# A change to a kernel

A Trainium2 kernel in Tile. Each change is traced through the code before it is run; then its result is given, and at the end why.

## The inputs

From the reference program:

~~~python
D_MODEL = 1024
BATCH = 1
SEQ = 1024
DEPTH = 2
DEC_BATCH = 8
DEC_SEQ = 8
PAST_LEN = 512
PAGE_SIZE = 128
N_META = 16
N_A_LAYERS = DEPTH // 2
N_B_LAYERS = DEPTH - N_A_LAYERS
H_A = 8
DK_A = D_MODEL // (2 * H_A)
DV_A = D_MODEL // H_A
CHUNK_A = 64
GATE_CAP = 15.0
H_B = 16
DH_B = D_MODEL // H_B
Q_BLOCK = 128
D_FF = -(-8 * D_MODEL // (3 * 256)) * 256
EPS = 1e-6
kernel_name = 'fox_mlstm_yoco_step'
_drawn_inputs = setup_inputs
def setup_inputs(seed: int = 0) -> dict:
    key = jax.random.key(seed)
    ks = jax.random.split(key, 32)
    f32 = jnp.float32
    n_pages = PAST_LEN // PAGE_SIZE
    n_phys = (DEC_BATCH * n_pages * 5) // 4
    HK, HV, HD = H_A * DK_A, H_A * DV_A, H_B * DH_B
    def nrm(k, shape, scale=1.0):
        return jax.random.normal(k, shape, f32) * scale
    def gain(k, shape):
        return 1.0 + 0.05 * jax.random.normal(k, shape, f32)
    page_table = jax.random.permutation(ks[8], n_phys)[:DEC_BATCH * n_pages].reshape(DEC_BATCH, n_pages).astype(jnp.int32)
    return {
        'x_prompt': nrm(ks[0], (BATCH, SEQ, D_MODEL)),
        'x_sample': nrm(ks[1], (DEC_BATCH, DEC_SEQ, D_MODEL)),
        'state_C': nrm(ks[2], (N_A_LAYERS, DEC_BATCH, H_A, DK_A, DV_A), 0.5),
        'state_n': nrm(ks[3], (N_A_LAYERS, DEC_BATCH, H_A, DK_A), 0.5),
        'state_m': nrm(ks[4], (N_A_LAYERS, DEC_BATCH, H_A)),
        'cache_k': nrm(ks[5], (n_phys, PAGE_SIZE, H_B, DH_B)),
        'cache_v': nrm(ks[6], (n_phys, PAGE_SIZE, H_B, DH_B)),
        'cache_logf': jax.nn.log_sigmoid(3.0 + nrm(ks[7], (n_phys, PAGE_SIZE, H_B))),
        'page_table': page_table,
        'meta_tokens': nrm(ks[9], (N_META, D_MODEL)),
        'norm_a': gain(ks[10], (N_A_LAYERS, D_MODEL)),
        'w_in_a': nrm(ks[11], (N_A_LAYERS, D_MODEL, 2 * HK + 2 * HV + 2 * H_A), D_MODEL ** -0.5),
        'b_ig_a': nrm(ks[12], (N_A_LAYERS, H_A), 0.5),
        'b_fg_a': 3.0 + nrm(ks[13], (N_A_LAYERS, H_A), 0.5),
        'mh_norm_a': gain(ks[14], (N_A_LAYERS, H_A, DV_A)),
        'w_out_a': nrm(ks[15], (N_A_LAYERS, HV, D_MODEL), HV ** -0.5),
        'norm_kv': gain(ks[16], (D_MODEL,)),
        'w_kvf': nrm(ks[17], (D_MODEL, 2 * HD + H_B), D_MODEL ** -0.5),
        'b_fg_b': 3.0 + nrm(ks[18], (H_B,), 0.5),
        'k_norm_b': gain(ks[19], (DH_B,)),
        'norm_b': gain(ks[20], (N_B_LAYERS, D_MODEL)),
        'w_qo_b': nrm(ks[21], (N_B_LAYERS, D_MODEL, HD + D_MODEL), D_MODEL ** -0.5),
        'q_norm_b': gain(ks[22], (N_B_LAYERS, DH_B)),
        'w_out_b': nrm(ks[23], (N_B_LAYERS, HD, D_MODEL), HD ** -0.5),
        'norm_ffn': gain(ks[24], (DEPTH, D_MODEL)),
        'w_gate_up': nrm(ks[25], (DEPTH, D_MODEL, 2 * D_FF), D_MODEL ** -0.5),
        'w_down': nrm(ks[26], (DEPTH, D_FF, D_MODEL), D_FF ** -0.5),
        'norm_final': gain(ks[27], (D_MODEL,)),
    }
def setup_inputs(seed=0):
    import zlib
    import numpy as np
    out = dict(_drawn_inputs(seed))
    spreads = {}
    factors = {'cache_logf': 2.945, 'norm_b': 8.0, 'q_norm_b': 8.0}
    for name, (base, spread) in spreads.items():
        noise = np.random.default_rng([zlib.crc32(name.encode()), seed]).standard_normal(out[name].shape)
        drawn = base * np.exp(spread * noise) if base else spread * noise
        out[name] = __import__('jax').numpy.asarray(drawn.astype(out[name].dtype))
    for name, factor in factors.items():
        out[name] = (out[name] * factor).astype(out[name].dtype)
    return out
~~~

## The kernel

This version passes the check below. Parts that the changes do not touch are left out, as marked.

~~~python
from contextlib import ExitStack
import concourse.bass as bass
import concourse.tile as tile
from concourse import mybir
from concourse.masks import make_identity
F32 = mybir.dt.float32
F32R = mybir.dt.float32r
I32 = mybir.dt.int32
AF = mybir.ActivationFunctionType
ALU = mybir.AluOpType
AX = mybir.AxisListType
PSUM = bass.MemoryType.PSUM
DRAM = bass.MemoryType.DRAM
P = 128
D = 1024
KT = D // P
# ... lines 17 to 23 left out
TT = [(0, T0)] + [(T0 + P * i, T0 + P * (i + 1)) for i in range(SEQ // P)]
NT = len(TT)
GRP = [(0, 1, 2), (3, 4, 5), (6, 7, 8)]
TS = [(TT[g[0]][0], TT[g[-1]][1]) for g in GRP]
SL = max(b - a for a, b in TS)
HA, DK, DV = 8, 64, 128
HB, DH = 16, 64
DFF = 2816
NF = DFF // P
PAGE, NPG = 128, 4
PAST = PAGE * NPG
# ... lines 35 to 37 left out
G_A, G_F, G_KV, G_B, G_FIN, G_MH = 0, 8, 24, 32, 40, 48
NG = 56
LOW = (7, 8, 9, 6)
BLOCKS = ((17, 15, 18, 10), (8, 2, 9, 13), (12, 1, 5, 4), (14, 0, 11, 7), (6, 3))
SAME = {16: 4, 19: 14}
STAGED = (15, 18, 10, 2, 9, 13, 12, 1, 5, 4, 6, 14, 0, 11)
SINGLE = {17: (1, 1), 8: (0, 0), 7: (1, 3), 3: (0, 2)}
SUMS = ((10, (0, 1), (0, 2), -1), (13, 10, (1, 1), -1), (15, 13, (1, 2), 1), (18, (0, 0), (1, 1), 1),
        (2, (0, 0), (1, 0), -1), (9, 2, (1, 3), 1), (12, (1, 0), (1, 3), -1), (1, 10, 12, 1),
        ((5, 4), 1), (11, 9, (0, 3), -1), (0, (0, 1), (1, 1), -1), ((6, 14), 0))
# ... lines 48 to 71 stand in the diff
        (15, 1, ((1, 1, -1),), None, True), (0, -1, ((1, 2, -1),), (1, 2), False),
        (6, 1, ((1, 2, 1),), None, True), (7, -1, ((0, 2, -1),), (0, 2), False))
class PairWeights:
    def __init__(self, net, w, slots, H):
        self.net, self.w, self.H, self.slots = net, w, H, slots
        self.both = [(slots[2 + g], slots[LOW[g]]) for g in range(4)]
        self.at = {r: (g, i) for g, b in enumerate(BLOCKS) for i, r in enumerate(b)}
    def raw(self, x, f, k, n=1):
        at, o = (self.slots[f], 0) if x < 2 else (self.H[x % 2], f * KT * P)
        o += k * 2 * P
        return at[:, o : o + n * 2 * P]
    def load(self, x):
        c0 = x % 2 * DFF + x // 2 * 2 * P
        for f in range(2):
            self.net.nc.sync.dma_start(self.raw(x, f, 0, 4).rearrange("p (k n) -> p k n", k=KT),
# ... lines 87 to 91 left out
    def place(self, r, n=1, low=True):
        g, i = self.at[r]
        return self.both[g][low][:, i * 2 * P : (i + n) * 2 * P]
# ... lines 95 to 104 left out
    def sums(self, x, part=slice(None)):
# ... lines 106 to 114 left out
    def split(self, x, g):
        runs = []
        for r in BLOCKS[g]:
            at = self.staged(r) if r in STAGED else None
            if at and runs and runs[-1][2] and runs[-1][2][0] is at[0] and runs[-1][2][1] + runs[-1][1] == at[1]:
                runs[-1][1] += 1
            else:
                runs.append([r, 1, at])
        for r, n, _ in runs:
            src = self.source(x, r, n)
            self.net.split(src, self.place(r, n, False), self.place(r, n))
    def part(self, r):
        return [self.place(SAME.get(r, r), 1, low).rearrange("p (k n) -> p k n", k=2) for low in (False, True)]
class Mix:
    def __init__(self, net, H, g, pp):
        self.net, self.nc, self.H, self.g, self.pp = net, net.nc, H, g, pp
# ... lines 131 to 133 left out
    def add(self, o, a, b, pool=False):
        (self.nc.gpsimd if pool else self.nc.vector).tensor_tensor(out=o, in0=a, in1=b, op=ALU.add)
    def sub(self, o, a, b, pool=False):
        (self.nc.gpsimd if pool else self.nc.vector).tensor_tensor(out=o, in0=a, in1=b, op=ALU.subtract)
# ... lines 138 to 171 left out
    def places(self, at, rs):
# ... lines 173 to 228 left out
class Net:
    def __init__(self, ctx, tc, I, O):
        self.ctx, self.tc, self.nc, self.I, self.O = ctx, tc, tc.nc, I, O
        self.n = 0
    def pool(self, name, bufs=1, **kw):
        if kw.get("space") is not DRAM:
            kw.setdefault("reuse_waits", "tile")
        return self.tc.tile_pool(name=name, bufs=bufs, **kw)
    def uid(self, s):
        self.n += 1
        return f"{s}_{self.n}"
# ... lines 240 to 245 left out
        nc, I = self.nc, self.I
        c = self.ctx.enter_context(self.pool("const"))
        self.dram = self.ctx.enter_context(self.tc.tile_pool(name="scr", bufs=1, space=DRAM))
# ... lines 249 to 270 left out
        self.wp = ctx.enter_context(self.pool(self.uid("wpool"), **(side or {"side": "right"})))
# ... lines 272 to 309 left out
    def split(self, src, hi, lo):
        self.nc.scalar.copy(hi, src)
        self.nc.vector.tensor_tensor(out=lo, in0=src, in1=hi.bitcast(F32), op=ALU.subtract)
# ... lines 313 to 346 left out
    def tm_proj(self, pieces, g, pp, tag, bufs, evac, then=None, halves=None, only=None):
        n = sum(p.shape[1] for p in pieces)
        halves = halves or [self.tm_half(pieces, g, z) for z in range(2)]
        for i, (t0, t1) in enumerate(TT):
            if only is not None and i != only:
                continue
            m = t1 - t0
            ps = pp.tile([P, 512], F32, name=self.uid("tmps"), tag=tag, bufs=bufs)
            for k in range(KT):
                wh, wl = halves[k // 4]
                xh, xl = self.x_tile(i, k)
                self.mm3(ps[:m, :n], xh, xl, wh[:, k % 4, :], wl[:, k % 4, :], k == 0, k == KT - 1)
            evac(i, m, ps)
            if then and i % 3 == 2:
                then(i // 3)
    def add_sq(self, H, t, m, sp, x, late=KT - 1):
        nc = self.nc
        t0, t1 = TS[t]
# ... lines 365 to 373 left out
    def norm_x(self, H, t, g, sp, pp, inplace=False, psum=False):
        nc = self.nc
        t0, t1 = TS[t]
# ... lines 377 to 405 left out
    def run(self):
        nc, tc, I, O, ctx = self.nc, self.tc, self.I, self.O, self.ctx
# ... lines 408 to 410 left out
        self.wmin = 0
        self.slots = None
        self.spare = []
        self.comb = {}
        cy, cb = ExitStack(), ExitStack()
        with ExitStack() as c1:
            self.xp = c1.enter_context(self.pool("x"))
            with ExitStack() as c2:
# ... lines 419 to 423 left out
                H = [v[:, : KT * SL].rearrange("p (k n) -> p k n", k=KT) for v in vt]
# ... lines 425 to 434 left out
                slots[x] = wp.tile([P, n], F32R, name=self.uid("slot"))
# ... lines 436 to 438 left out
            H = [hp.tile([P, KT, SL], F32, name=f"Ht{t}") for t in range(3)]
            self.mlp(H, I["w_out_b"][0], 1, early=(cw, slots, ws))
    def mlp(self, H, w, l, heads=None, cb=None, early=None):
        nc = self.nc
        E = mybir.EngineType
        fixed, order = ExitStack(), ExitStack()
        self.sums = {}
        full = H
        H = [h[:, :, : t1 - t0] for h, (t0, t1) in zip(full, TS)]
        flat = [h.rearrange("p k n -> p (k n)") for h in full]
        with self.pool(self.uid("nsp")) as sp, self.pool(self.uid("npp"), bufs=2, space=PSUM) as pn:
# ... lines 450 to 465 left out
            if cb:
                cw = cb
                wp = cw.enter_context(self.pool(self.uid("slots"), side="right"))
                slots = {x: wp.tile([P, self.wmin], F32 if x < 2 else F32R, name=self.uid("slot")) for x in range(10)}
            else:
                cw, slots, ws = early
                wp = cw.enter_context(self.pool(self.uid("slots"), side="right"))
                for x in (4, 9, 5, 6):
                    slots[x] = wp.tile([P, KT * P], F32R, name=self.uid("slot"))
            with ExitStack() as c:
# ... lines 476 to 478 left out
                wp = c.enter_context(self.pool(self.uid("wo")))
# ... lines 480 to 487 left out
                for m in range(len(ws), KT):
                    cut = lambda a: a[:, : KT * P].rearrange("p (k n) -> p k n", k=KT)
                    if cb:
                        raw = cut(slots[m % 3 - 1]) if m % 3 else wp.tile([P, KT, P], F32, name=self.uid("woraw"), tag="raw", bufs=1)
                    else:
                        raw = cut(slots[1 - m % 2])
# ... lines 494 to 518 left out
                weights = PairWeights(self, self.I["w_gate_up"][l], slots, flat)
                mix = Mix(self, full, G_F + 8 * l, pn)
                pad = lambda: nc.gpsimd.memset(full[0][:, :, TS[0][1] :], 0.0)
                if heads:
# ... lines 523 to 533 left out
                    for t, m in ((0, 3), (1, 0), (1, 1), (0, 4), (1, 2), (0, 5), (1, 3), (0, 6), (1, 4), (0, 7), (1, 5),
# ... lines 535 to 541 left out
                        elif t and m > 4:
                            for _ in range(3):
                                next(run, None)
                    for _ in run:
                        pass
                else:
# ... lines 548 to 550 left out
                    run = mix.zero()
                    weights.load(0)
                    for m in range(KT):
                        unit(1, m, m)
                        next(run, None)
                        if m > 4:
                            next(run, None)
                    for _ in run:
# ... lines 559 to 565 stand in the diff
                    if x != 6:
# ... lines 567 to 572 stand in the diff
                        weights.load(1)
                    if x in (5, 7):
                        weights.plain_split(1, (x - 5) // 2)
                for _ in run:
                    pass
                self.slots = slots
            with cw if not cb else ExitStack():
                def each(t, m, x):
                    if cb or t < 2 or x < KT - 2:
# ... lines 582 to 585 left out
                        if x == KT - 1:
                            nc.vector.tensor_tensor(out=self.sums[t], in0=self.sums[t], in1=self.sq(0)[:, :n], op=ALU.add)
                if cb:
# ... lines 589 to 597 stand in the diff
        setattr(cls, f.__name__, f)
        return f
    return deco
@_add(Net)
def load_x(self, sq, split):
    nc, I = self.nc, self.I
    with self.pool("lx", bufs=2) as lp, self.pool("lxp", bufs=2, space=PSUM) as pp:
# ... lines 605 to 616 left out
            r = lp.tile([P, 2], F32, name="r0", bufs=3)
# ... lines 618 to 635 left out
        for i, (t0, t1) in enumerate(TT):
# ... lines 637 to 656 left out
            ahead = i + (2 if i > 1 else 1)
# ... lines 658 to 688 left out
def phase_a(self, vt):
    nc, I, O = self.nc, self.I, self.O
    E = mybir.EngineType
# ... lines 692 to 696 left out
    with ExitStack() as c3:
# ... lines 698 to 710 left out
        with ExitStack() as cw, self.pool("ppA0", bufs=4, space=PSUM) as pp:
            self.wpools(cw, 3, 4)
            def part(c):
                c0 = 2 * HA * DK + 256 * c
                def evac(i, m, ps):
                    nc.scalar.copy(v(i)[:m, 2 * c : 2 * c + 2, :DV], ps[:m, :256].rearrange("p (h d) -> p h d", h=2))
                    if c == 3:
                        nc.scalar.copy(gates[:m, i, :], ps[:m, 256:272])
                return [w_in[:, c0 : c0 + 256]] + ([w_in[:, 3072:3088]] if c == 3 else []), evac
            with self.tc.manual_schedule(engines={E.PE, E.DVE, E.Activation}):
                cols, evac = part(3)
                held, ahead = [], []
                for i in self.load_x(v(NT - 1)[:, :, :DV], lambda z: held.append(self.tm_half(cols, None, z))):
                    if i > 5 and len(ahead) < 2:
                        ahead.append(self.tm_half(part(0)[0], None, i - 6))
                    if i > 1:
# ... lines 727 to 739 stand in the diff
        self.cache_prep()
        def qk_evict(m, t, ps):
# ... lines 742 to 746 left out
        def qk_out():
            for m in range(8):
                wh, wl = self.load_w([w_in[:, m * P : (m + 1) * P]])
                for t in (0, 1):
                    n = TS[t][1] - TS[t][0]
                    ps = pp.tile([P, 512], F32, name=self.uid("mmA"), tag="mmA")
                    self.fm_cols(ps[:, :n], wh, wl, t)
                    qk_evict(m, t, ps)
                    yield
# ... lines 756 to 768 left out
        def rest_out():
# ... lines 770 to 776 left out
            for x, (_, m, ts, evict) in enumerate(plan):
                wh, wl = ws.pop(0)
# ... lines 779 to 792 left out
        def heads(pp, tag, op, deep):
            ready, behind = [], []
            todo = [(t, h) for t in (0, 1, 2) for h in left[t]]
            def ahead():
# ... lines 797 to 807 left out
            def gate(t):
# ... lines 809 to 814 left out
                part = self.gate_head(t, left[t].pop(0), v, ready.pop(0)[0], pp, tag)
# ... lines 816 to 829 left out
def cache_prep(self):
    nc, I = self.nc, self.I
# ... lines 832 to 834 left out
    with self.pool("cp") as sp, self.pool("cpp", space=PSUM) as pp:
# ... lines 836 to 842 left out
        cs = sp.tile([P, PAST], F32, name="cs")
        lt = sp.tile([P, PAST], F32, name="csl")
        on = sp.tile([P, PAST], F32, name="cso")
# ... lines 846 to 855 left out
def rec_prep(self, kp, gates, rp, pp):
    nc, I, O = self.nc, self.I, self.O
    tm, den, ssq = self.fin
    if True:
# ... lines 860 to 901 left out
        if True:
# ... lines 903 to 956 left out
            for i0, i1 in ((0, 1), (1, 5), (5, NT)):
                ps = pp.tile([P, 4, 104], F32, name=self.uid("tps"), tag="r")
                L = TT[i0][1] - TT[i0][0]
# ... lines 960 to 971 left out
    nc, I, O = self.nc, self.I, self.O
# ... lines 973 to 976 left out
        for _ in range(n):
# ... lines 978 to 983 left out
    E = mybir.EngineType
# ... lines 985 to 987 left out
        r0 = cr.enter_context(self.pool("rec0"))
# ... lines 989 to 1068 left out
def chunk_load(self, i, rp, pp, kp, C, v, qkD, eD, wD, tm, eb=None):
    nc = self.nc
    t0, t1 = TT[i]
    L = t1 - t0
# ... lines 1073 to 1079 left out
    loads = [(qk[:, :, :L], qkD[:, :, t0:t1].rearrange("m p t -> p m t"))]
# ... lines 1081 to 1088 left out
    nc, I = self.nc, self.I
# ... lines 1090 to 1107 left out
def chunk_decay(self, i, R, tm, mask):
    nc = self.nc
    L = TT[i][1] - TT[i][0]
# ... lines 1111 to 1116 left out
def chunk_scores(self, i, R, rp, pp, kp, C, v, qkD, eD, wD, tm, f):
    nc = self.nc
    L = TT[i][1] - TT[i][0]
# ... lines 1120 to 1166 left out
def chunk_out(self, i, R, rp, pp, kp, C, v, qkD, eD, wD, tm, den, ssq, f, sp=None, exp=None):
    nc = self.nc
    L = TT[i][1] - TT[i][0]
    Cp = C[(i + 1) % 2]
    at, qw = R["eb"], R["qw"]
# ... lines 1172 to 1225 left out
def squares(self, i, rp, v, ssq, junk=None):
    L = TT[i][1] - TT[i][0]
# ... lines 1228 to 1232 left out
def first_states(self, R, sp, pp, v, wcS, bm, f):
# ... lines 1234 to 1247 left out
    L = T0
    for y, hx in R["nps"]:
        nc.gpsimd.tensor_copy(v(0)[:L, hx, :DV], y[:L])
    for _ in R["squares"]():
# ... lines 1252 to 1266 left out
def norm_heads(self, t, v, rp):
# ... lines 1268 to 1283 left out
    def part(x, i):
        L = TT[i][1] - TT[i][0]
        nc.vector.tensor_tensor(
            out=v(i)[:L, :, :DV], in0=v(i)[:L, :, :DV], in1=f[:L, x, :].unsqueeze(2).broadcast_to([L, HA, DV]),
            op=ALU.mult)
    parts = [lambda x=x, i=i: part(x, i) for x, i in enumerate(GRP[t])]
    if t == 2:
        self.late = parts
        yield
    for p in parts:
        p()
        yield
@_add(Net)
def gate_head(self, t, h, v, og, pp, tag):
# ... lines 1298 to 1303 left out
        t0, t1 = TT[i]
        nc.tensor.transpose(ps[:, t0 - g0 : t1 - g0], v(i)[: t1 - t0, h, :DV], self.ident[: t1 - t0, : t1 - t0])
    y = og[:, :n]
    nc.vector.scalar_tensor_tensor(out=y, in0=ps[:, :n], scalar=self.gain[:, G_MH + h : G_MH + h + 1], in1=y,
# ... lines 1308 to 1314 stand in the diff
    wd = I["w_down"][l]
    size = [b - a for a, b in TS]
    width = {"s1": 0, "s5": 0, "n10": 0, "n20": 0, "n21": 1}
    hT = {x: self.dram.tile([P, 7, size[x[1] if isinstance(x, tuple) else width.get(x, 2)]], F32, name=self.uid(f"hT{l}"))
          for x in (*{y for z in FIRST.values() for y in z}, *MINUS.values())}
    hT.update({t: self.dram.tile([P, 1, n], F32, name=f"hT{l}_{t}") for t, n in enumerate(size)})
    cg = ExitStack()
    with self.pool(f"fs{l}") as fp, self.pool(f"ffnp{l}", space=PSUM) as pp:
        fs0 = fp.tile([P, SL], F32, name=f"fs{l}")
        fp = cg.enter_context(self.pool(f"ffn{l}"))
        Tx = {x: tuple(fp.tile([P, 4, SL], F32R, name=f"T{l}_{x}{s}") for s in "hl") for x in (2, 1, 4)}
        more = [tuple(fp.tile([P, 2, SL], F32R, name=f"U{l}_{r}{s}") for s in "hl") for r in (9, 6)]
        weights.both.append(tuple(fp.tile([P, 4 * P], F32R, name=f"wl{l}{s}") for s in "hl"))
        col = lambda h, o: flat[h][:, o : o + SL]
        fs = {"s1": (self.ns[:, 0], col(2, 4 * SL)), "c15": (col(0, 6 * SL), col(2, 5 * SL)),
              "s2": (self.ns[:, 1], col(2, 6 * SL)), "e": (fs0, col(2, 7 * SL)), "t4": (col(1, 6 * SL), self.nr),
              "v2": (col(1, 7 * SL), col(0, 7 * SL))}
        turn = {"s2": "v2", "v2": "e", "e": "t4", "t4": "s2"}
        bank = lambda nm, tag: pp.tile([P, 512], F32, name=self.uid(nm), tag=tag, bufs=2 if tag == "f" else 4)
        tt = nc.vector.tensor_tensor
        add = lambda o, i, j: tt(out=o, in0=i, in1=j, op=ALU.add)
        sub = lambda o, i, j: tt(out=o, in0=i, in1=j, op=ALU.subtract)
        keep = {}
        negs = []
# ... lines 1339 to 1345 stand in the diff
                return h_put(o, t, 0)
# ... lines 1347 to 1356 stand in the diff
            n = min(hT[x].shape[2], hT[y].shape[2])
            nc.gpsimd.dma_start(hT[x][:, a:b, :n], hT[y][:, a:b, :n], accum_op=ALU.add)
        class Unit:
            def __init__(u, x):
                u.odd, u.f, u.b, u.c = x % 2, x // 2 * 2, {}, {}
                u.at = {}
                for c in fs:
# ... lines 1364 to 1366 left out
                    u.at[c] = fs[o][x % 2]
            def p(u, r, b):
                n = size[0] if r in PURE else SL
                new = b not in u.b
                if new:
                    u.b[b] = bank(f"m{b}", "f" if b in (1, 3) else "d")
                w, x = weights.part(r), mix.X[r]
# ... lines 1374 to 1377 left out
            def copy(u, c, b, n=SL):
                if c not in u.c:
                    u.c[c] = u.at[c]
                nc.scalar.copy(u.c[c][:, :n], u.b[b][:, :n])
            def mark(u, c, f, i, j, n=SL):
                g = lambda z: (u.b[z] if isinstance(z, int) else u.c[z])[:, :n]
                if c not in u.c:
                    u.c[c] = u.at[c]
                f(u.c[c][:, :n], g(i), g(j))
            def out(u, c, i, t):
# ... lines 1388 to 1394 stand in the diff
            def steps(u, v):
                z = size[0]
                u.p(17, 0)
                u.copy("s1", 0)
# ... lines 1399 to 1401 left out
                u.copy("c15", 2, z)
# ... lines 1403 to 1407 left out
                yield
# ... lines 1409 to 1457 left out
        wide = lambda a: a.rearrange("p k n -> p (k n)")
        steps = []
# ... lines 1460 to 1470 left out
        place = {x: [] for x in ("raw", "wh", "wl", "tmp", "xh", "xl")}
        wraw, wother, wpart, xraw, xpart = {}, {}, {}, {}, {}
        def w_load(e=nc.sync):
# ... lines 1474 to 1481 left out
            def get(t, z, k, j, n, o=0, d=wd):
                z, r = (slice(512 * z, 512 * z + 512), (7 * k + j) * P) if d is wd else (slice(0, 512), j * P)
                e.dma_start(t[:, o : o + n], d[r : r + n * P, z].rearrange("(k p) n -> p k n", p=P))
            js = [j for j in ts if j < 7]
            if js:
                if p in RAW:
                    get(w, *RAW[p], js[0], len(js))
                elif src:
                    wother[i] = place["raw"].pop(0)
                    get(w, *src[0], js[0], len(js))
                    get(wother[i], *src[1], js[0], len(js))
                else:
                    get(w, 0, 0, js[0], len(js), 0, self.comb[l][p])
            if len(js) < len(ts):
                get(w, last[0], 3, 0, 1, len(js))
            return True
        def w_sub(i):
# ... lines 1499 to 1505 stand in the diff
                n = len(steps[i][2])
                wpart[i] = [place[x].pop(0) for x in ("wh", "wl")]
                self.split(wraw[i][:, :n], *(t[:, :n] for t in wpart[i]))
                place["raw"].append(wraw[i])
        def x_load(e=nc.sync):
            i = len(xraw)
            if i == len(steps) or not place["tmp"]:
                return False
            p, _, ts, last, n, *_ = steps[i]
            xraw[i] = place["tmp"].pop(0)
# ... lines 1516 to 1537 left out
        def h_load(t, a, b):
            nc.gpsimd.dma_start(H[t][:, a:b], self.hD[:, a:b, TS[t][0] : TS[t][1]])
# ... lines 1540 to 1544 left out
        spare = ((self.ns[:, 1], fs0), (self.ns[:, 0], self.nr), (self.ns[:, 1], fs0))
        def direct(x, t):
            n, ends = size[t], []
            for f in range(2):
# ... lines 1549 to 1563 left out
                ends.append(evict)
# ... lines 1565 to 1571 left out
        m.sub(y(0, 1), y(0, 1), y(1, 1))
        m.sub(y(1, 1), y(1, 1), y(3, 0))
        m.cast(18, y(0, 1), -1.0)
        m.cast(6, y(1, 1))
        m.root(2)
        for evict in ends:
# ... lines 1578 to 1583 stand in the diff
            if i:
                m.rest_block(2, ks[i - 1])
            if i == 2:
                ends[0]()
        m.rest_block(2, last)
        ends[1]()
# ... lines 1590 to 1595 stand in the diff
        m.sub(y(1, 0), y(1, 0), y(1, 2))
        m.cast(10, y(1, 0))
# ... lines 1598 to 1600 left out
        m.sub(y(0, 0), y(0, 0), y(0, 2))
        m.cast(9, y(0, 0), -1.0)
        m.sub(y(2, 0), y(2, 0), y(1, 2))
        m.cast(13, y(2, 0), -1.0)
        m.rest(10, y(1, 0))
        m.sub(y(2, 2), y(0, 0), y(3, 2))
        m.add(y(3, 2), y(2, 0), y(3, 2))
        m.rest(9, y(0, 0), -1.0)
        m.rest(13, y(2, 0), -1.0)
# ... lines 1610 to 1615 stand in the diff
        m.cast(12, y(2, 1), -1.0)
        m.sub(y(0, 1), y(0, 1), y(1, 2))
        weights.sums(2)
        m.rest(8, y(1, 1))
        m.rest(12, y(2, 1), -1.0)
# ... lines 1621 to 1626 stand in the diff
        ends = direct(1, 2)
        m.cast(17, y(0, 1))
# ... lines 1629 to 1632 left out
        weights.load(3)
        weights.split(2, 1)
        ends[0]()
        m.rest(19, y(3, 1))
        weights.split(2, 4)
        weights.split(2, 2)
        ends[1]()
        weights.sums(3, slice(0, 9))
        u = Unit(2)
        for g, _ in enumerate(u.steps(None)):
            if g == 0:
                weights.split(2, 3)
            if g == 1:
                m.cast(7, y(2, 2), -1.0)
                m.rest(7, y(2, 2), -1.0)
                weights.split(3, 0)
                weights.sums(3, slice(9, None))
                weights.load(4)
            if g == 2:
                weights.split(3, 1)
                m.cast(3, y(3, 2), -1.0)
                m.rest(3, y(3, 2), -1.0)
# ... lines 1655 to 1660 stand in the diff
            for x in range(3, NF - 1):
                u = Unit(x)
                for g, _ in enumerate(u.steps(v)):
                    if g < 3:
                        if g < 2:
                            weights.split(x, 3 + g)
                        weights.split(x + 1, g)
                    if g == 1:
                        weights.sums(x + 1, slice(9, None))
                        if x + 2 < NF:
                            weights.load(x + 2)
                    if g == 2:
                        for y in ACCUMULATE.get(x, ()):
                            h_add(*y)
# ... lines 1675 to 1682 stand in the diff
            u = Unit(NF - 1)
            for g, _ in enumerate(u.steps(v)):
                if g < 2:
                    weights.split(NF - 1, 3 + g)
# ... lines 1687 to 1706 stand in the diff
                return r[-1].rearrange("p k n -> p (k n)")[:, : 2 * SL].rearrange("p (k n) -> p k n", k=2)
            self.ny = ny
# ... lines 1709 to 1717 left out
            for _ in tail:
                pass
# ... lines 1720 to 1727 stand in the diff
                x_load()
            w_sub(2)
# ... lines 1730 to 1737 stand in the diff
                    fin = fin()
                norms = after(t) if after else end(fin, pp, t)
            def evict(ev):
                for m in range(4):
                    for z, t, f in ev:
                        h = H[t][:, 4 * z + m]
                        tt(out=h, in0=h, in1=acc[m][:, : size[t]], op=ALU.add if f > 0 else ALU.subtract)
                for z, t, f in ev:
                    gone[z, t] = gone.get((z, t), 0) + 1
                    if gone[z, t] == sum(e[:2] == (z, t) for d in DOWN for e in d[2]):
                        x0 = 4 * ((1 - z, t) in gone and gone[1 - z, t] < 0)
                        gone[z, t] = -1
                        pend.extend(lambda t=t, m=4 * z + m, x=x0 + m: each(t, m, x) for m in range(4))
                        if x0 and t < 2:
                            pend.append(lambda t=t: ends(t))
            for i, (p, s, ts, last, n, lead, ev) in enumerate(steps):
# ... lines 1754 to 1760 stand in the diff
                            nc.tensor.matmul(acc[m][:, :c], w[a][:, k, m * P : m * P + P], x[b][:, k, :c],
                                             start=lead and k == q == 0, stop=k == len(ts) - 1 and q == 2,
                                             skip_group_check=True)
                for y, r in zip(("wh", "wl", "xh", "xl"), (*w, *x)):
                    place[y].append(r)
                if ev and (len(ts) == 1 or i == len(steps) - 1):
# ... lines 1767 to 1770 left out
                while len(wraw) <= i + 8 and w_load():
                    pass
                while len(xraw) <= i + 8 and x_load():
                    pass
                if ev and len(ts) == 2 and i < len(steps) - 1:
# ... lines 1776 to 1787 stand in the diff
                    if pend:
                        pend.pop(0)()
            if after:
                end(dp, pp, after(2))
            else:
# ... lines 1793 to 1819 stand in the diff
    return g
@_add(Net)
def final(self, H, t, gr, sp, pools):
    nc, O = self.nc, self.O
    pp, pn = pools
# ... lines 1825 to 1830 left out
    tiles = [(x, i, TT[i][0], TT[i][1]) for x, i in enumerate(GRP[t])]
# ... lines 1832 to 1834 left out
    for x, i, t0, t1 in tiles:
        L = t1 - t0
        for g in range(2):
# ... lines 1838 to 1852 left out
            for xx, gg in (((0, 0), (0, 1)) if x == 0 else ((x, g),)):
                _, ii, a, b = tiles[xx]
                L = b - a
# ... lines 1856 to 1865 left out
def first_values(self, fp, pp, norm):
    nc = self.nc
    self.value_scratch()
    halves = self.vhalves
    for t in range(3):
        vs = self.ny(f"vf{t}").rearrange("p k t -> p (k t)").rearrange("p (i d) -> p i d", i=3)
        for x, i in enumerate(GRP[t]):
            m = TT[i][1] - TT[i][0]
            ps = pp.tile([P, 512], F32, name=self.uid("tmps"), tag="f", bufs=2)
            for k in range(KT):
                wh, wl = halves[k // 4]
# ... lines 1877 to 1883 left out
def first_weights(self, z):
# ... lines 1885 to 1893 left out
def value_rows(self, t, i0, cs):
    O = self.O
    n = t.shape[1]
    flat = lambda a: a.rearrange("t h d -> t (h d)")
# ... lines 1898 to 1905 left out
def phase_b(self, ys, w7, cb):
    nc, I, O = self.nc, self.I, self.O
# ... lines 1908 to 1916 left out
    with self.pool("fb", bufs=2) as fp, self.pool("fbp", bufs=2, space=PSUM) as pp:
# ... lines 1918 to 1930 left out
        flat = lambda a: a.rearrange("t h d -> t (h d)")
        for c in (3, 1, 2):
            vs = fp.tile([P, NT, 256], F32, name=f"vst{c}", tag="vst")
            def evac(i, m, ps):
# ... lines 1935 to 1938 left out
            cs = slice(256 * c, 256 * c + 256)
# ... lines 1940 to 1949 left out
        for w, g, gi, dst in ((wkv, G_KV, 0, self.kD), (wqo, G_B, 1, self.qD)):
            gcol = gc[:, gi : gi + 1]
            for c in range(4):
                raw = fp.tile([P, NT, 256], F32, name=self.uid("raw"), tag="raw")
# ... lines 1954 to 1956 left out
                def evac(i, m, ps):
# ... lines 1958 to 1962 left out
                def turn(q, v4, c=c, raw=raw, gi=gi, gcol=gcol, dst=dst):
                    for hp in range(2):
# ... lines 1965 to 1980 left out
                        if q == 0:
                            st = ys[:, f] if gi else fp.tile([P, T0], F32, name=self.uid("bst"), tag="bst")
                            nc.vector.tensor_scalar(out=st, in0=ps[:, :T0], scalar1=gcol, scalar2=None, op0=ALU.mult)
                            if gi == 0:
                                nc.gpsimd.dma_start(self.kS[f], st)
                    if gi == 0:
                        nc.gpsimd.tensor_tensor(out=v4, in0=v4, in1=gn.unsqueeze(1).broadcast_to([P, 12, DH]),
                                                op=ALU.mult)
                    if gi == 0 and q == 2:
                        out_rows(raw, flat(O["p_k"][0]), flat(O["s_k"].rearrange("b t h d -> (b t) h d")),
                                 slice(256 * c, 256 * c + 256))
                def then(q, raw=raw, ss=ss, turn=turn):
# ... lines 1993 to 1995 left out
                    v4 = raw[:, qs, :].rearrange("p i (h d) -> p (i h) d", d=DH)
                    nc.vector.tensor_tensor(out=v4, in0=v4, in1=ss[:, qs, :].rearrange(
                        "p i h -> p (i h)").unsqueeze(2).broadcast_to([P, 12, DH]), op=ALU.mult)
# ... lines 1999 to 2009 stand in the diff
        n = TS[0][1]
        ps = pp.tile([P, 512], F32, name="og0ps", tag="b", bufs=4)
        self.fm_cols(ps[:, :n], *w0, 0)
        behind.pop()()
        for x in range(2):
            s = fp.tile([P, NT, 256], F32, name=f"og0s{x}", tag="vst").rearrange("p i d -> p (i d)")[:, 1900 : 1900 + n]
# ... lines 2016 to 2019 left out
    with self.pool("spp") as sp, self.pool("sp2", bufs=2) as s2, self.pool("gb", bufs=3) as fp, \
            self.pool("spps", bufs=2, space=PSUM) as pp:
        def gates():
            for m in range(7):
                if m == 4:
                    self.w7 = gate(7, keep=w7)
                wh, wl = gate(m) if m else w0
# ... lines 2027 to 2039 left out
        with self.tc.manual_schedule(engines={mybir.EngineType.PE}):
# ... lines 2041 to 2043 left out
    self.wmin = 0
    self.slots = None
@_add(Net)
def forget(self, lf):
    nc, I, O = self.nc, self.I, self.O
# ... lines 2049 to 2066 left out
        on = fp.tile([HB, NP], F32, name="onB")
# ... lines 2068 to 2078 left out
def softmax_rows(self, pool, s, n, mx, cq, tag, bufs=3, divide=True):
    nc = self.nc
    L = s.shape[0]
# ... lines 2082 to 2091 left out
    nc, I, O = self.nc, self.I, self.O
# ... lines 2093 to 2096 left out
    on = sp.tile([P, NQ], F32, name="cson")
# ... lines 2098 to 2149 left out
def load_page(self, sk, b, part=range(NPG)):
# ... lines 2151 to 2159 left out
    nc, I, O = self.nc, self.I, self.O
# ... lines 2161 to 2169 left out
        for _ in range(n):
# ... lines 2171 to 2255 left out
    early = [s2.tile([P, 8, PAGE], F32, name=f"kT0{n}", tag="kT") for n in range(2)]
# ... lines 2257 to 2336 left out
    for _ in fill:
# ... lines 2338 to 2577 left out
        E = mybir.EngineType
        with tc.manual_schedule(engines={E.PE, E.DVE, E.Activation, E.Pool}):
# ... lines 2580 to 2661 left out
    arrays, I, O = {}, {}, {}
# ... lines 2663 to 2665 left out
        I[name] = nc.dram_tensor(f"in_{name}", a.shape, _mybir.dt.from_np(a.dtype), kind="ExternalInput").ap()
# ... lines 2667 to 2672 left out
~~~

## The check

Each version is built for the chip and then run in the instruction-level simulator with its race detector on. The run must end, and the outputs must be finite and agree with the reference within bounds. A version can fail by a data race, a semaphore race, a deadlock, NaN or inf, wrong values, a read of memory that it has not written, or a refusal by the build. The simulator fills memory that was never written with NaN and refuses most reads of bytes that still belong to an earlier tile. Tile gives a tile its slot at its first write; tiles of one tag take their slots in the order in which the code first writes them, while other ready work may be reordered; a deadlock over slots is found when the kernel is built.

## Change 1, to the kernel above

~~~diff
--- before.py
+++ after.py
@@ -48,24 +48,27 @@
 PURE = (15, 2, 11, 0)
 RAW = {1: (0, 0), 3: (0, 2), 5: (1, 0), 6: (1, 1)}
 SOURCE = {4: ((0, 1), (0, 2)), 15: ((1, 1), (1, 2))}
-PAIRS = ((2, 0, 0, 1), (12, 1, 0, 2), (7, 0, 1, 3), (9, 4, 3, 4))
+COMBINED = ((2, (0, 0), None), (11, (0, 2), None), (12, (1, 0), None), (2, None, (0, 1)), (7, (0, 1), None),
+            (11, None, (1, 2)), (9, (0, 2), None), (8, 2, None), (12, None, (1, 2)), (13, 11, None), (8, None, (1, 1)),
+            (7, None, (1, 1)), (13, None, (1, 0)), (10, 8, None), (14, 13, None), (9, None, (1, 1)), (10, None, (1, 0)),
+            (14, None, (0, 0)))
 ACTS = {1: ("s1", 1), 2: ((1, 0), 1), 3: ("s3", 1), 4: ((1, 1), 1), 5: ("s5", 1), 6: ("s6", 1), 7: ("s7", -1),
         8: ("s8", 1), 9: ("s9", 1), 10: ((0, 2), 1), 11: ("s11", -1), 12: ((2, 0), 1), 13: ("s13", 1), 14: ((0, 1), 1),
         15: ((2, 2), 1)}
 FIRST = {(0, 0): ("s1", "s5"), (0, 1): ((0, 1), "s13", "s11"), (0, 2): ((0, 2), "s8"), (1, 0): ((1, 0),),
          (1, 1): ((1, 1), "s3", "s9"), (1, 2): ("s6",), (2, 0): ((2, 0),), (2, 1): ((2, 1),), (2, 2): ((2, 2),)}
 MINUS = {(1, 0): "n10", (1, 2): "s7", (2, 0): "n20", (2, 1): "n21"}
-LATER = (("s5", "n20"), ("s13", (2, 0)), ("s3", (2, 0)), ("s3", (2, 1)), ("s11", "n21"), ("s11", (2, 2)), ("s9", (2, 2)),
+LATER = (("s5", "n20"), ("s13", (2, 0)), ("s3", (2, 0)), ("s11", "n21"), ("s9", (2, 2)), ("s3", (2, 1)), ("s11", (2, 2)),
          ("s6", (2, 2)))
-ACCUMULATE = {9: (("s1", (0, 1), 0, 4), ("s1", (0, 1), 4, 7)), 11: (("s5", (0, 2), 0, 4), ("s5", (0, 2), 4, 7)),
-              15: (("s8", (1, 0), 0, 4), ("s8", (1, 0), 4, 7), ("s6", (1, 0), 0, 4)),
-              16: (("s6", (1, 0), 4, 7), ("s7", (0, 2), 0, 4), ("s7", (0, 2), 4, 7)),
-              17: (("s7", (1, 1), 0, 4), ("s7", (1, 1), 4, 7)), 18: (("s1", "n10", 0, 4), ("s1", "n10", 4, 7)),
+ACCUMULATE = {9: (("s1", (0, 1), 0, 4), ("s5", (0, 2), 0, 4)), 11: (("s1", (0, 1), 4, 7), ("s5", (0, 2), 4, 7)),
+              15: (("s8", (1, 0), 0, 4), ("s6", (1, 0), 0, 4), ("s8", (1, 0), 4, 7)),
+              16: (("s6", (1, 0), 4, 7), ("s7", (0, 2), 0, 4), ("s1", "n10", 0, 4)),
+              17: (("s7", (0, 2), 4, 7), ("s7", (1, 1), 0, 4)), 18: (("s1", "n10", 4, 7), ("s7", (1, 1), 4, 7)),
               19: tuple((a, b, 0, 4) for a, b in LATER[:4]), 20: tuple((a, b, 0, 4) for a, b in LATER[4:])}
-DOWN = ((12, 1, ((1, 0, 1), (1, 1, -1)), None, True), (14, 1, ((0, 1, 1),), None, False),
+DOWN = ((2, 1, ((0, 0, 1),), None, True), (8, -1, ((0, 2, -1),), None, False), (10, 1, ((1, 2, 1),), None, False),
+        (5, -1, ((1, 0, -1),), (1, 0), False),
+        (12, 1, ((1, 0, 1), (1, 1, -1)), None, True), (14, 1, ((0, 1, 1),), None, False),
         (1, -1, ((0, 0, -1),), (0, 0), False),
-        (2, 1, ((0, 0, 1),), None, True), (8, -1, ((0, 2, -1),), None, False), (10, 1, ((1, 2, 1),), None, False),
-        (5, -1, ((1, 0, -1),), (1, 0), False),
         (13, 1, ((0, 0, 1),), None, True), (3, -1, ((0, 1, -1),), None, False), (11, 1, ((1, 1, 1),), (1, 1), False),
         (4, 1, ((0, 2, 1),), None, True), (0, 1, ((0, 1, 1),), (0, 1), False),
         (9, 1, ((0, 2, 1), (1, 1, 1)), None, True),
@@ -559,7 +562,8 @@
                         pass
                 run = mix.one()
                 fixed.close()
-                order.enter_context(self.tc.manual_schedule(engines={E.PE, E.DVE, E.Activation}))
+                order.enter_context(self.tc.manual_schedule(engines={E.PE, E.DVE, E.Activation, E.Pool}))
+                comb = self.combine(l)
                 rows = (4, 5, 6, 7, 0, 1, 2, 3) if cb else range(KT)
                 for x, m in enumerate(rows):
                     unit(2, m, x)
@@ -567,6 +571,8 @@
                         next(run, None)
                     if x > 1:
                         mix.gained(2, rows[x - 2])
+                    if x in (1, 5):
+                        next(comb)
                     if x in (2, 3):
                         weights.plain_split(0, x - 2)
                     if x == 3:
@@ -589,9 +595,9 @@
                     def after(t):
                         nc.gpsimd.dma_start(self.hD[:, :, TS[t][0] : TS[t][1]], H[t])
                         return self.norm_x(H, t, None, sp, pn, psum=t < 2)
-                    self.ffn(H, flat, l, weights, order, mix, each, after, self.first_values, cw, cb, self.first_weights)
+                    self.ffn(H, flat, l, weights, order, mix, comb, each, after, self.first_values, cb, self.first_weights)
                 else:
-                    self.ffn(H, flat, l, weights, order, mix, each, None,
+                    self.ffn(H, flat, l, weights, order, mix, comb, each, None,
                              lambda fin, pp, last: self.final(H, last, fin, sp, (pp, pn)), cw)
 def _add(cls):
     def deco(f):
@@ -727,13 +733,9 @@
                         self.tm_proj(cols, None, pp, "mm0", 4, evac, halves=held, only=i - 2)
                 for i in (NT - 2, NT - 1):
                     self.tm_proj(cols, None, pp, "mm0", 4, evac, halves=held, only=i)
-            with self.pool("wcA") as wc:
-                for c in range(3):
-                    cols, evac = part(c)
-                    for j in ((0, 1, 2), (3, 4), (5, 6))[c]:
-                        self.combine(0, j, lambda x: wc.tile([P, 512], F32, name=self.uid("wc"), tag=f"wc{x}",
-                                                             bufs=2 if isinstance(x, tuple) else 1))
-                    self.tm_proj(cols, None, pp, "mm0", 4, evac, halves=None if c else ahead)
+            for c in range(3):
+                cols, evac = part(c)
+                self.tm_proj(cols, None, pp, "mm0", 4, evac, halves=None if c else ahead)
         pp = c3.enter_context(self.pool("ppA", bufs=2, space=PSUM))
         cq = ExitStack()
         self.wpools(cq, 2, 3, side="left")
@@ -1308,7 +1310,7 @@
                                    op0=ALU.mult, op1=ALU.mult)
     return lambda: self.split(y, yh[:, h, :], yl[:, h, :])
 @_add(Net)
-def ffn(self, H, flat, l, weights, order, mix, each, after, end, cw, cb=None, early=None):
+def ffn(self, H, flat, l, weights, order, mix, comb, each, after, end, cw, early=None):
     nc, I = self.nc, self.I
     E = mybir.EngineType
     fixed = lambda *e: self.tc.manual_schedule(engines={E.PE, *e})
@@ -1339,7 +1341,7 @@
         def h_put(o, x, j):
             n = min(hT[x].shape[2], o.shape[1])
             nc.sync.dma_start(hT[x][:, j, :n], o[:, :n])
-        def h_out(o, f, t):
+        def h_out(o, f, t, c=None):
             o = o[:, : size[t]]
             k, j = divmod(f, 7)
             if k == 3:
@@ -1347,10 +1349,11 @@
             for x in FIRST[k, t]:
                 h_put(o, x, j)
             if (k, t) in MINUS:
-                negs.append((o, MINUS[k, t], j))
-        def h_minus():
-            while negs:
-                o, x, j = negs.pop(0)
+                negs.append((c, o, MINUS[k, t], j))
+        def h_minus(cs):
+            for y in [y for y in negs if y[0] in cs]:
+                negs.remove(y)
+                _, o, x, j = y
                 nc.scalar.activation(o, o, AF.Copy, scale=-1.0)
                 h_put(o, x, j)
         def h_add(x, y, a, b):
@@ -1388,7 +1391,7 @@
                 o, n = u.c[c], size[t]
                 if u.odd:
                     tt(out=o[:, :n], in0=o[:, :n], in1=keep[t, i][:, :n], op=ALU.mult)
-                    h_out(o, u.f + i, t)
+                    h_out(o, u.f + i, t, c)
                 else:
                     nc.scalar.activation(o[:, :n], o[:, :n], AF.Silu)
                     keep[t, i] = o
@@ -1499,7 +1502,7 @@
             if i in wother:
                 n = len(steps[i][2])
                 a, b = (t[:, :n] for t in (wraw[i], wother[i]))
-                nc.gpsimd.tensor_tensor(out=a, in0=a, in1=b, op=ALU.subtract)
+                sub(a, a, b)
                 place["raw"].append(wother.pop(i))
         def w_split(i):
             if i < len(steps):
@@ -1578,6 +1581,7 @@
             evict()
         m.inverse(2)
         ends = direct(1, 0)
+        next(comb)
         for i, k in enumerate(ks):
             (m.scaled if k == last else m.times)(2, k)
             m.cast_block(2, k)
@@ -1590,6 +1594,7 @@
         m.rest(18, y(0, 1), -1.0)
         m.rest(6, y(1, 1))
         ends = direct(0, 1)
+        next(comb)
         m.cast(2, pure(0))
         m.cast(0, pure(2))
         m.sub(y(3, 2), y(3, 2), y(2, 2))
@@ -1610,6 +1615,7 @@
         ends[1]()
         weights.load(2)
         ends = direct(0, 2)
+        next(comb)
         m.sub(y(1, 1), y(0, 1), y(0, 2))
         m.cast(8, y(1, 1))
         m.sub(y(2, 1), y(2, 1), y(0, 2))
@@ -1621,6 +1627,7 @@
         for evict in ends:
             evict()
         ends = direct(1, 1)
+        next(comb)
         weights.split(2, 0)
         for evict in ends:
             evict()
@@ -1655,6 +1662,8 @@
             if g == 3:
                 weights.split(3, 2)
                 weights.sums(4, slice(0, 9))
+            if g % 2:
+                next(comb)
         order.close()
         with fixed(E.Pool):
             v = u
@@ -1675,8 +1684,10 @@
                     if g == 3:
                         if x + 2 < NF:
                             weights.sums(x + 2, slice(0, 9))
-                        if x % 2 == 0:
-                            h_minus()
+                    if x % 2 == 0 and g != 2:
+                        h_minus((("s1", "v2"), ("t4", "c15"), (), ("s2", "e"))[g])
+                    if g == 3:
+                        next(comb, None)
                 v = u
         dn = ExitStack()
         with fixed(E.DVE, E.Activation, E.Pool, E.SP):
@@ -1687,20 +1698,29 @@
             tail = u.tail()
             next(tail)
             cg.close()
-            cw.close()
+            if not early:
+                cw.close()
             dp = dn.enter_context(self.pool(f"dn{l}"))
             kinds = {"r": ("raw", 4 * P, F32), "w": ("wh", 4 * P, F32R), "v": ("wl", 4 * P, F32R), "t": ("tmp", SL, F32),
                      "x": ("xh", SL, F32R), "y": ("xl", SL, F32R)}
             got = {}
-            for x in ("x0 y0 x1 y1 x3 y3 x4 y4 t0 t1 x2 y2 r0 r1 r2 w3 w0 v0 " + (
-                    "w1 v1 w2 v3 t2 t3 v2 w4 v4" if cb else "t2 w4 v3 w1 v1 w2 v2 v4 t3")).split():
+            for x in ("x0 y0 x1 y1 x3 y3 x4 y4 t0 t1 x2 y2 r2 w3 v3 t2" if early else
+                      "x0 y0 x1 y1 x3 y3 x4 y4 t0 t1 x2 y2 r0 r1 r2 w3 w0 v0 t2 w4 v3 w1 v1 w2 v2 v4 t3").split():
                 nm, n, dt = kinds[x[0]]
                 got[nm, int(x[1])] = dp.tile([P, 2, n], dt, name=self.uid(f"dn{l}{nm}"))
+            if early:
+                view = lambda y: self.slots[y][:, : KT * P].rearrange("p (k n) -> p k n", k=2)
+                for x in range(2):
+                    got["raw", x] = view(x)
+                for x, y in ((0, 0), (1, 1), (2, 2), (4, 3)):
+                    got["wh", x], got["wl", x] = view(2 + y), view(LOW[y])
             for nm, x in sorted(got):
                 place[nm].append(got[nm, x])
             x0, x1, x2 = ([wide(x) for x in self.new_x(t)] for t in range(3))
             self.sq = lambda x: x2[1].bitcast(F32)[:, x % 2 * SL : x % 2 * SL + SL]
-            ring = {"n": list(place["raw"]), "v": list(place["tmp"][:3])}
+            ring = {"n": place["raw"][:3], "v": place["tmp"][:3]}
+            if early:
+                ring = {"n": [got["raw", 2], got["tmp", 0]], "v": [got["tmp", 1], got["tmp", 2]]}
             def ny(nm):
                 r = ring[nm[0]]
                 r.append(r.pop(0))
@@ -1720,8 +1740,8 @@
             cols = lambda x, n, at: x.bitcast(F32)[:, at : at + 2 * n].rearrange("p (k n) -> p k n", k=2)
             place["raw"] += [cols(x2[0], 4 * P, y * KT * P) for y in range(3)]
             place["tmp"] += [cols(x2[1], SL, 2 * SL * (y + 1)) for y in range(3)]
-            h_load(0, 4, 8)
-            h_load(1, 4, 8)
+            h_load(0, 0, 4)
+            h_load(2, 0, 4)
             w_split(2)
             x_split(2)
             while len(wraw) < 7 and w_load():
@@ -1730,8 +1750,10 @@
             fin = None if after else lambda: self.final_setup(x0[1].bitcast(F32)[:, :D])
             part = lambda x: x.bitcast(F32)[:, : 7 * SL]
             self.outs = dict(enumerate((part(x0[0]), part(x1[0]), part(x1[1]))))
-            loads = {0: h_minus, 2: lambda: h_load(1, 0, 4), 4: lambda: h_load(0, 0, 4), 10: lambda: h_load(2, 0, 8)}
+            loads = {0: lambda: h_minus(fs), 3: lambda: h_load(2, 4, 8), 6: lambda: h_load(0, 4, 8),
+                     9: lambda: h_load(1, 4, 8), 12: lambda: h_load(1, 0, 4)}
             acc, pend, norms, gone = {}, [], iter(()), {}
+            banks = 0
             def ends(t):
                 nonlocal norms, fin
                 if fin and t == 0:
@@ -1754,7 +1776,8 @@
                 w, x = wpart[i], xpart[i]
                 for m in range(4):
                     if lead:
-                        acc[m] = bank("dps", "d")
+                        acc[m] = bank("dps", "f" if banks in (4, 5) or early and banks % 6 > 3 else "d")
+                        banks += 1
                     for k in range(len(ts)):
                         for q, (a, b) in enumerate(((0, 0), (0, 1), (1, 0))):
                             c = SL if lead and k == q == 0 else n
@@ -1776,12 +1799,12 @@
                     evict(ev)
                 if i in loads:
                     loads[i]()
-                if 4 <= i < 12:
-                    h_add(*LATER[i - 4], 4, 7)
+                if i in (1, *range(4, 18, 2)):
+                    h_add(*LATER[i // 2 - (i > 1)], 4, 7)
                 if early and i in (len(steps) - 3, len(steps) - 2):
-                    y = len(steps) - 1 - i
                     self.spare = [[wide(place[x].pop(0)) for x in ("raw", "wh", "wl")]]
-                    early(2 - y)
+                    print("spare", [(k) for k, v in got.items() if any(v is y for y in ())], [str(y)[:80] for y in self.spare[0]])
+                    early(i - len(steps) + 3)
                 for _ in range(2 if p in (6, 7) else 1):
                     next(norms, None)
                 for _ in range(99 if i == len(steps) - 1 else 2):
@@ -1793,27 +1816,18 @@
                 for _ in end(fin, pp, 2):
                     pass
             dn.close()
-    if cb:
-        wp = cb.enter_context(self.pool(self.uid("slots"), side="right"))
-        self.slots = {x: wp.tile([P, self.wmin], F32 if x < 2 else F32R, name=self.uid("slot")) for x in range(10)}
-        self.slot = 0
-@_add(Net)
-def combine(self, l, j, place):
-    nc, w = self.nc, self.I["w_down"][l]
-    comb = self.comb.setdefault(l, {})
-    if not comb:
-        comb.update({p: self.dram.tile([7 * P, 512], F32, name=f"wc{l}_{p}") for p in (2, 7, 8, 9, 10, 11, 12, 13, 14)})
-    t = {}
-    for z, k in ((0, 1), (1, 1), (0, 2), (1, 0), (1, 2), (0, 0)):
-        t[z, k] = place((z, k))
-        r = (7 * k + j) * P
-        nc.gpsimd.dma_start(t[z, k], w[r : r + P, 512 * z : 512 * z + 512])
-    for p, a, b, at in ((7, (0, 1), (1, 1), 0), (9, (0, 2), (1, 1), 0), (2, (0, 0), (0, 1), (0, 1)), (8, 2, (1, 1), (1, 1)),
-                        (11, (0, 2), (1, 2), (0, 2)), (12, (1, 0), (1, 2), (1, 2)), (10, 8, (1, 0), (0, 1)),
-                        (13, 11, (1, 0), (1, 0)), (14, 13, (0, 0), (0, 0))):
-        t[p] = t[at] if at else place(p)
-        nc.vector.tensor_tensor(out=t[p], in0=t[a], in1=t[b], op=ALU.add)
-        nc.gpsimd.dma_start(comb[p][j * P : j * P + P], t[p])
+@_add(Net)
+def combine(self, l):
+    e, w = self.nc.gpsimd, self.I["w_down"][l]
+    half = lambda z, k: w[7 * k * P : 7 * k * P + 7 * P, 512 * z : 512 * z + 512]
+    comb = self.comb[l] = {}
+    for p, a, b in COMBINED:
+        if a is not None:
+            comb[p] = self.dram.tile([7 * P, 512], F32, name=f"wc{l}_{p}")
+            e.dma_start(comb[p], half(*a) if isinstance(a, tuple) else comb[a])
+        else:
+            e.dma_start(comb[p], half(*b), accum_op=ALU.add)
+        yield
 @_add(Net)
 def final_setup(self, g):
     self.nc.scalar.dma_start(g, self.I["norm_final"].partition_broadcast(P))
@@ -1999,11 +2013,6 @@
                     if behind:
                         behind.pop()()
                     behind.append(lambda: turn(q, v4))
-                if 4 * gi + c < 7:
-                    wide = [fp.tile([P, NT, 256], F32, name=self.uid("wcv"), tag="vst").rearrange("p i d -> p (i d)")
-                            for _ in range(2)]
-                    places = [y[:, z * 512 : z * 512 + 512] for y in wide for z in range(4)]
-                    self.combine(1, 4 * gi + c, lambda x: places.pop())
                 self.tm_proj([w[:, 256 * c : 256 * c + 256]], g, pp, "b", 4, evac, then)
         gate = lambda m, **kw: self.load_w([wqo[:, D + m * P : D + (m + 1) * P]], G_B, **kw)
         w0 = gate(0)
~~~

### Trace

1. The hunks in order.
 - Constants: `PAIRS` becomes `COMBINED`. `LATER`, `ACCUMULATE` and `DOWN` are reordered.
 - `mlp`: Pool joins the fixed order, and `comb` is a generator advanced at x = 1 and 5. The `ffn` arguments change.
 - Phase A and phase B: the old `combine` calls and their scratch go.
 - `h_out`/`h_minus`: entries carry the name c and are drained by name.
 - `w_sub`: the subtraction moves from Pool to DVE.
 - `ffn`: `next(comb)` calls are added. For `early`, `cw` stays open and slots 0 to 9 stand in for ten `dn` tiles. The rings change.
 - `h_load` order, `acc` bank tags and `h_add` steps change. A `print` is added.
 - The end of `ffn` no longer reopens the slots or sets `self.slot = 0`. `combine` now works by DRAM DMAs.

2. Does `COMBINED` give the old sums? Entries 1 and 4 give 2 = (0,0)+(0,1). Entries 2 and 6 give 11 = (0,2)+(1,2). Entries 3 and 9 give 12 = (1,0)+(1,2). Entries 5 and 12 give 7 = (0,1)+(1,1). Entries 7 and 16 give 9 = (0,2)+(1,1). Entry 8 copies 2 after it is finished and entry 11 adds (1,1), giving 8. Entry 10 copies the finished 11 and entry 13 adds (1,0), giving 13. Entries 14 and 17 give 10 = 8+(1,0). Entries 15 and 18 give 14 = 13+(0,0). All nine match the removed table.

3. Are all 18 issued before a read? There are two in the row loop, then four at `direct(1,0)`, `(0,1)`, `(0,2)`, `(1,1)`. `g % 2` in Unit(2) gives g = 1 and 3, making 8. From x = 3, one per unit at g = 3 issues entry 9 at x = 3 and entry 18 at x = 12. `w_load` reads `self.comb[l][p]` only after unit 21. The dictionary is made at the first `next`, earlier still.

4. Are the accumulating DMAs legal and ordered? They run on `gpsimd`, and the Trainium skill's DMA page allows accumulate on SWDGE only. It also warns that an accumulate beside another access of the same bytes loses data unless the earlier semaphore is waited for. Each `comb[p]` is a DRAM tile, so the copy, the add and the later read are tracked accesses and receive those waits. Each side is [896, 512] F32, which on 16 engines is 56 rows each, and no destination element repeats.

5. Is `ACCUMULATE` still whole? For x = 9 to 18 the old table has seven pairs in two parts each, 14 adds. The new counts are 2+2+3+3+2+2 = 14, with both halves of s1+(0,1), s5+(0,2), s8+(1,0), s6+(1,0), s7+(0,2), s7+(1,1) and s1+n10. Sources: s1+n10 for j 0 to 3 at x = 16 needs f 7 to 10, made by units up to 11. s5+(0,2) for j 0 to 3 at x = 9 needs f 0 to 3. (2,0) for j 0 to 3 at x = 19 needs f up to 17, whose outputs for t = 0 fall in x = 17.

6. Are the later halves added before their loads? `i in (1, *range(4, 18, 2))` gives i = 1, 4, 6, ..., 16, and the index `i // 2 - (i > 1)` gives 0, 1, 2, ..., 7, so every `LATER` entry occurs once. With four steps per product, p 5 occupies steps 12 to 15. Its j = 4 is step 14, loaded no earlier than i = 6, after s5 += n20 at i = 1. p 13 follows 12, 14 and 1, so it starts at step 28 and its j = 4 is loaded from i = 22. s13 was completed at i = 4. s3 and s11 come later still.

7. Is each H half loaded before `evict`? H[0][0:4] and H[2][0:4] load before the loop. The evictions are (0,0) at 3, (0,2) at 7, (1,2) at 11, (1,0) at 15, (1,0)/(1,1) at 19 and (0,1) at 23. The loads are H[2][4:8] at 3, H[0][4:8] at 6, H[1][4:8] at 9 and H[1][0:4] at 12. Each precedes its use. The `fs` columns in H[2] start at 4*SL, and `h_minus(fs)` at i = 0 precedes the load at 3 that replaces them.

8. Can named draining miss an entry? The groups are s1/v2, t4/c15 and s2/e, which are all six keys of `fs`. The last call passes the dictionary, whose membership is by key. Whether each `v.out` lies before its yield is in left-out lines. No printed line contradicts the grouping.

9. PSUM: `banks` 0 to 3 take tag d and 4, 5 take f. Without `early` the rest take d. With it, `% 6 > 3` rotates four d and two f. The pools have 4 d, 2 f and 2 `npp` banks, eight in all. At i = 15 the two-tile branch evicts before i = 16 begins its lead, so a reused d bank has its reader issued first. `banks` is local to `ffn`, where the loop sits, so it needs no nonlocal.

10. Does leading with p 2 expose unwritten columns through `c = SL`? hT[(1,0)] is size[0] wide, but so was hT[(2,0)] of the old leader p 12, and p 2 also led a group whose next product evicts t = 2. The padding lines (among 1516 to 1537) are left out. The new leader has the same width as the old one and is read in the same way.

11. Slots as workspace: raw takes 0, 1. `view(2 + y)` takes 2 to 5 and LOW takes 7, 8, 9, 6, so none repeats. Views are [P, 2, 512], F32 for raw and F32R for the split pair. wh 3, wl 3, raw 2 and three tmp tiles come from `dn`. Ten 4 KiB tiles and t3 leave `dn` while ten slots stay. The exact growth depends on the unprinted `wmin`.

12. Rings: for `early`, n holds raw 2 and tmp 0, and v holds tmp 1 and tmp 2. Raw is 1024 wide and tmp 768, both at least 2*SL = 768. vf2 reuses vf0's tile after its readers under tracked waits.

13. The ending: `self.slots = slots` in `mlp` keeps the still-open tiles for phase B. `self.slot = 0` has gone, and its other assignments, if any, lie in left-out lines. No printed line shows a read of it. The `print` only formats strings. The DVE `sub` in `w_sub` has F32 SBUF operands.

14. Weighing: sums, counts, load order and banks all close. The riskiest new access is the chain copy, accumulate, read on `comb`, closed by `accum_op=ALU.add` on tracked DRAM tiles. What remains open is the dropped `self.slot` and the unseen `out` positions, so a pass is the likelier forecast.

Verdict before the run: it passes the check (chance of passing: 66 in 100).

### Result

The version passed the check.

## Why change 1 passed

A near version deadlocked:

~~~text
DeadlockException: Deadlock detected!
Tile fin_1229_29537 (needed by I-29538, InstMatmult from kernel.py::1855) is waiting for a slot of tag 'f' of pool 'ffnp1' (bufs=2); all of that tag's slots are held by dps_1225_29339, dps_1226_29343.
If the tiles on a line above must be live at the same time, raise bufs= for their tag or give some of them another tag.
  line 2678, in kernel: with tile.TileContext(nc) as tc:
~~~

From that version to this one:

~~~diff
--- before.py
+++ after.py
@@ -1777,5 +1777,5 @@
                 for m in range(4):
                     if lead:
-                        acc[m] = bank("dps", "d" if banks % 6 < 4 else "f")
+                        acc[m] = bank("dps", "f" if banks in (4, 5) or early and banks % 6 > 3 else "d")
                         banks += 1
                     for k in range(len(ts)):
~~~

The easiest break was the PSUM tag of the accumulators, not the combined weights. Each `lead` takes four banks and keeps them through its group's products. The near version gave tag `f` to every index with `banks % 6` of 4 or 5. At layer 1 those two slots also serve `final`, whose `norms` steps run between the steps of the products.

By the printed `DOWN`, t = 0 has its last contribution at product 13, which leads banks 8 to 11. The near version puts 10 and 11 in `f` and holds them through products 3 and 11. A `fin` tile is then requested while both slots are held. The message names pool `ffnp1`, tag `f` with bufs=2, and two `dps` holders. Banks 10 and 11 are the likely pair; the message gives no bank index.

The passing line limits `f` at layer 1 to `banks in (4, 5)`. These belong to the group of products 12, 14 and 1, which ends before product 13, so no final work exists yet. Layer 0 may rotate. Its `after` calls `norm_x` with `pn`, and `first_values`, which takes `f`, comes only after the loop; its last banks, 24 to 27, are `d`.

The rule, a tag's slots held while ordered work needs another, comes from the message. The DMA sums hold too: each destination is a tracked DRAM tile.

On a chip. No chip run of this version is shown, and a pass in the simulator leaves that open.

The trace in hindsight. The forecast was right. The decisive place was step 9, which gave the tag rotation correctly but tested only the reuse of `d` banks. It never asked who else takes tag `f` in or after the loop: `final` at layer 1, whose steps for t = 0 and 1 run inside the loop, and `first_values` at layer 0, which runs after it. Step 14 then named the `comb` chain as the riskiest access, while the near run shows the deadlock lay in the bank tags. Steps 8, 10, 11 and 13 left points on unprinted lines: the place of `v.out`, the padding, the value of `wmin` and the readers of `self.slot`. The pass settles these for the check: the build found space, and no stale read or missing attribute arose.

To carry over. When accumulators held across several products borrow another tag's PSUM slots, list every other user of that tag and check that none is issued, in the fixed order, before the held banks are evicted. Do this for each layer's branch.
